# A change to a kernel

A Trainium2 kernel in raw Bass. Each change is traced through the code before it is run; then its result is given, and at the end why.

## The inputs

From the reference program:

~~~python
D_MODEL = 1024
BATCH = 1
SEQ = 1024
DEPTH = 1
DEC_BATCH = 8
DEC_SEQ = 1
PAST_LEN = 8192
PAGE_SIZE = 128
D_MIX = D_MODEL
ATTN_WIDTH = D_MIX // 2
S5_WIDTH = D_MIX - ATTN_WIDTH
HEAD_DIM = 64
V_DIM = 2 * HEAD_DIM
N_HEADS = ATTN_WIDTH // V_DIM
ROT_DIM = HEAD_DIM // 4
ROPE_THETA = 500000.0
Q_BLOCK = 128
S5_GROUP = 16
S5_GROUPS = S5_WIDTH // S5_GROUP
S5_STATE = 64
N_GROUPS_MOE = 4
EXP_PER_GROUP = 8
N_EXPERTS = N_GROUPS_MOE * EXP_PER_GROUP
TOP_K_IN_GROUP = 2
D_EXPERT = D_MODEL // 4
PROJ_COLS = 2 * N_HEADS * HEAD_DIM * 2 + N_HEADS * V_DIM + S5_WIDTH
EPS = 1e-5
NEG_INF = -1e30
kernel_name = "hymba_diffattn_s5_hmoe_step"
~~~

The reference program's inputs, by name, type and shape:

~~~text
x_prompt: float32 [1, 1024, 1024]
x_sample: float32 [8, 1, 1024]
cache_k: float32 [1, 640, 128, 8, 64]
cache_v: float32 [1, 640, 128, 4, 128]
state_s5_re: float32 [1, 8, 32, 64]
state_s5_im: float32 [1, 8, 32, 64]
page_table: int32 [8, 64]
ln1_g: float32 [1, 1024]
w_in: float32 [1, 1024, 2048]
lambda_q1: float32 [1, 64]
lambda_k1: float32 [1, 64]
lambda_q2: float32 [1, 64]
lambda_k2: float32 [1, 64]
subln_g: float32 [1, 128]
s5_a_re: float32 [1, 32, 64]
s5_a_im: float32 [1, 32, 64]
s5_log_dt: float32 [1, 32]
s5_b_re: float32 [1, 32, 64, 16]
s5_b_im: float32 [1, 32, 64, 16]
s5_c_re: float32 [1, 32, 16, 64]
s5_c_im: float32 [1, 32, 16, 64]
s5_d: float32 [1, 512]
w_glu: float32 [1, 512, 512]
b_glu: float32 [1, 512]
w_out: float32 [1, 1024, 1024]
ln2_g: float32 [1, 1024]
w_router_group: float32 [1, 1024, 4]
b_router_group: float32 [1, 4]
w_router_expert: float32 [1, 4, 1024, 8]
b_router_expert: float32 [1, 4, 8]
w_gate: float32 [1, 32, 1024, 256]
w_up: float32 [1, 32, 1024, 256]
w_down: float32 [1, 32, 256, 1024]
ln_f_g: float32 [1024]
~~~

## The kernel

This version passes the check below. Parts that the changes do not touch are left out, as marked.

~~~python
import numpy as np
import concourse.bass as bass
from concourse import mybir
from contextlib import ExitStack
SEQ, NB, D = 1024, 8, 1024
TT = SEQ + NB
KD = D // 128
NT = SEQ // 128
H, HD, VD = 4, 64, 128
QKW = 2 * H * HD
PROJ = 4 * QKW
NPAGE, PG = 64, 128
# ... lines 13 to 19 left out
NROT = 8
# ... lines 21 to 27 left out
NE, EG, NG = 32, 8, 4
DE = D // 4
CAP = 128 - NB
MAXT = 52
# ... lines 32 to 40 left out
C_I8, C_I32, C_THR, C_TOK, C_VAL, C_TI = 688, 696, 728, 737, 746, 755
C_NH = C_TI + 128
C_END = C_NH + 1
# ... lines 44 to 68 left out
def streams():
# ... lines 70 to 109 left out
    S, C, T, O = [], [], [], []
# ... lines 111 to 145 left out
    fin += [(("pick1",), 0.0, [(("r", NT - 1), 0.5)]), (("pick2",), 0.0, [(("pick1",), 5.0)]),
            (("rank",), 3.1, [(("pick2",), 5.0)]), (("rt0",), 0.0, [(("rank",), 0.5)]), (("rt1",), 0.0, [(("rt0",), 9.0)]),
# ... lines 148 to 155 left out
def make_plan():
# ... lines 157 to 170 left out
    while True:
        heads = []
        for rank, k in enumerate(lists):
            if at[k] < len(lists[k]):
                unit, cost, after = lists[k][at[k]]
                if all(x in end for x, _ in after):
# ... lines 177 to 180 left out
                    heads.append((ready, rank, k))
# ... lines 182 to 184 left out
        ready, rank, k = min(soon, key=lambda x: x[1]) if soon else min(heads)
# ... lines 186 to 218 left out
def hymba_step(nc, io):
    f32, i32, u32 = mybir.dt.float32, mybir.dt.int32, mybir.dt.uint32
    ALU, ACT, AX = mybir.AluOpType, mybir.ActivationFunctionType, mybir.AxisListType.X
    MUL, ADD, SUB, MAX, MIN = ALU.mult, ALU.add, ALU.subtract, ALU.max, ALU.min
# ... lines 223 to 232 left out
    with ctx:
        def sb(name, shape, dt=f32):
            return ctx.enter_context(nc.sbuf_tensor(name, shape, dt))
        def sem(name):
            return ctx.enter_context(nc.semaphore(name))
        consts = sb("consts", [128, C_END])
        ident, ones = consts[:, C_ID:C_ID + 128], consts[:, C_ONE:C_ONE + 128]
        causal = consts[:, C_MASK:C_MASK + 128]
# ... lines 241 to 259 left out
        st = sb("st", [128, 32])
        arena = sb("arena", [128, 29304])
# ... lines 262 to 267 left out
        kT = region(0, H * SEQ, "p (h n) -> p h n", h=H)
        sq = region(0, 2 * TT, "p (s n) -> p s n", s=2)
        sumrow = region(2 * TT, TT)[0:1]
        diag = region(D, SEQ, "p (i n) -> p i n", i=NT)
# ... lines 272 to 280 left out
        rep = region(21632, SEQ)
        du = region(22656, QKW)[0:NB]
        ustage = [region(b, SEQ, "p (s c) -> p s c", s=CH) for b in (23808, 24896)]
# ... lines 284 to 314 left out
        x1 = region(0, (NT + 1) * D, "p (t n) -> p t n", t=NT + 1)
# ... lines 316 to 322 left out
        ids = sb("ids", [128, MAXT], u32)
        dst = sb("dst", [128, MAXT], u32)
        idc = sb("idc", [128, 8], u32)
        rows = sb("rows", [NB, 2], u32)
        wts = sb("wts", [128, 2, NT + 1])
        plan_t = sb("plan_t", [1, MAXT + 2], i32)
        R = [region(b, SEQ, "p (t n) -> p t n", t=NT) for b in (21504, 22528)]
        TO = [region(b, NT * MAXT, "p (t n) -> p t n", t=NT) for b in (23552, 23968)]
# ... lines 331 to 333 left out
        WX = [region(21504, 6144), ringf[:, 0:6144], region(9216, 6144), xmf[:, 0:6144]]
        Wgu = [w[:, 0:4096].rearrange("p (k n) -> p k n", k=KD) for w in WX]
        Wdn = [w[:, 4096:6144].rearrange("p (k n) -> p k n", k=2) for w in WX]
        hg = [qpad[:, :, :, :].rearrange("p h b n -> p (h b n)"), ringf[:, 6144:7168]]
        hgT = [x.rearrange("p (k n) -> p k n", k=KD) for x in (region(28280, 1024), xmf[:, 6144:7168])]
# ... lines 339 to 346 stand in the diff
        WA = ctx.enter_context(nc.psum_tensor("WA", [128, 512 * BANKS], f32))
        W = [WA[:, 1024 * i:1024 * i + 1024] for i in range(3)]
        ps_full = [sem(f"ps_full{i}") for i in range(BANKS)]
        ps_free = [sem(f"ps_free{i}") for i in range(BANKS)]
        s_cst, s_lamv, s_lam = sem("s_cst"), sem("s_lamv"), sem("s_lam")
        s_wk = [sem(f"s_wk{k}") for k in range(KD)]
        s_xk = [sem(f"s_xk{k}") for k in range(KD)]
        s_pg = [sem(f"s_pg{k}") for k in range(RING // QP)]
        s_pgfree = sem("s_pgfree")
        s_tab = sem("s_tab")
        s_sq, s_sqread, s_xg, s_rstd, s_rep = sem("s_sq"), sem("s_sqread"), sem("s_xg"), sem("s_rstd"), sem("s_rep")
        s_dq, s_drope, s_dst, s_qbd = sem("s_dq"), sem("s_drope"), sem("s_dst"), sem("s_qbd")
        s_u = sem("s_u")
        s_k, s_q, s_v, s_kr, s_qr, s_kT, s_qT = (sem(x) for x in (
            "s_k", "s_q", "s_v", "s_kr", "s_qr", "s_kT", "s_qT"))
        s_kst = [sem(f"s_kst{n}") for n in range(2)]
        s_vst = sem("s_vst")
        s_mx, s_exp, s_comb, s_ATs, s_att = sem("s_mx"), sem("s_exp"), sem("s_comb"), sem("s_ATs"), sem("s_att")
        s_ms, s_rs = sem("s_ms"), sem("s_rs")
        s_mix = sem("s_mix")
        s_score, s_evac, s_nk, s_m1, s_mT, s_mrep, s_mb, s_nb, s_pexp = (sem(x) for x in (
            "s_score", "s_evac", "s_nk", "s_m1", "s_mT", "s_mrep", "s_mb", "s_nb", "s_pexp"))
        s_l, s_lP, s_ptw, s_pv, s_o4, s_aP, s_ad, s_ad2, s_dmix = (sem(x) for x in (
            "s_l", "s_lP", "s_ptw", "s_pv", "s_o4", "s_aP", "s_ad", "s_ad2", "s_dmix"))
        s_ust = [sem(f"s_ust{n}") for n in range(2)]
        s_dve5, s_act5, s_ld5, s_uz, s_u5, s_Td, s_h0, s_dk = (sem(x) for x in (
            "s_dve5", "s_act5", "s_ld5", "s_uz", "s_u5", "s_Td", "s_h0", "s_dk"))
        s_pA, s_pB, s_pt5, s_ks, s_Xs, s_scan, s_sqy, s_gx, s_g5, s_y5, s_yst = (sem(x) for x in (
            "s_pA", "s_pB", "s_pt5", "s_ks", "s_Xs", "s_scan", "s_sqy", "s_gx", "s_g5", "s_y5", "s_yst"))
        s_zt, s_mix2, s_wl, s_wo, s_x1 = (sem(x) for x in ("s_zt", "s_mix2", "s_wl", "s_wo", "s_x1"))
        s_xo, s_sq2, s_h2, s_h2T = (sem(x) for x in (
            "s_xo", "s_sq2", "s_h2", "s_h2T"))
        s_hst = [sem(f"s_hst{n}") for n in range(2)]
        s_fx = sem("s_fx")
        s_rexp, s_rex2, s_oh, s_lst, s_route = (sem(x) for x in ("s_rexp", "s_rex2", "s_oh", "s_lst", "s_route"))
        m_w = [sem(f"m_w{n}") for n in range(4)]
        m_hg = [sem(f"m_hg{n}") for n in range(2)]
        m_st = [sem(f"m_st{n}") for n in range(2)]
        m_sd = [sem(f"m_sd{n}") for n in range(2)]
        m_T, m_hT, m_gu, m_th, m_he, m_heT, m_heS, m_y, m_ys = (sem(x) for x in (
# ... lines 387 to 393 stand in the diff
            p, n = SPOT[key][0:2]
            return WA[:, 512 * p:512 * p + 512 * n]
        def filled(*key):
            return ps_full[SPOT[key][0]], SPOT[key][2]
        def full_sem(*key):
            return ps_full[SPOT[key][0]]
        def free_sem(*key):
            return ps_free[SPOT[key][0]]
# ... lines 402 to 410 left out
        def _(sp):
            sp.dma_start(ptab[:, :], io["page_table"]).then_inc(s_tab, 16)
            for k in range(KD):
                sp.dma_start(xm[:, k, :], io["xT"][k, :, :]).then_inc(s_xk[k], 16)
                for n, w in enumerate((w_q, w_k, w_v, w_u)):
                    sp.dma_start(w[:, k, :], io["w_in"][n, k, :, :]).then_inc(s_wk[k], 16)
            sp.wait_ge(s_tab, 16)
            page_regs = [ctx.enter_context(sp.register(f"page{j}")) for j in range(GRP)]
            def eight(cache, first, unit, half):
                sp.load(page_regs, ptab[0:1, bass.ds(first, GRP)])
                pages = [sp.snap(x, min_val=0, max_val=POOL - 1) for x in page_regs]
                for n, j in enumerate((0, 2, 4, 6, 1, 3, 5, 7)):
                    if n % QP == 0:
                        sp.wait_ge(s_pgfree, unit * PARTS + (n // QP + 1))
                    sp.dma_start(ring[:, GRP * half + j, :], cache[bass.ds(pages[j], 1), :, :]
                                 .rearrange("a p n -> p (a n)")).then_inc(s_pg[PARTS * half + n // QP], 16)
            with sp.Fori(0, NPASS) as x:
                with sp.Fori(0, TURNS) as t:
# ... lines 429 to 432 left out
                with sp.Fori(0, SPP) as y:
                    with sp.Fori(0, TURNS) as t:
# ... lines 435 to 437 left out
            def weights(e, v):
                sp.dma_start(Wgu[v], io["w_gu"][e, :, :, :].rearrange("a p k n -> p (a k) n")).then_inc(m_w[v], 16)
                sp.dma_start(Wdn[v], io["w_dn"][e, :, :, :].rearrange("a p k n -> p (a k) n")).then_inc(m_w[v], 16)
            sp.wait_ge(s_route, 1)
            weights(slice(0, 1), 0)
            sp.wait_ge(s_pgfree, RING // QP + NB * 2 * NPAGE // QP)
            weights(slice(1, 2), 1)
            sp.wait_ge(*filled("o", NT))
            weights(slice(2, 3), 2)
            weights(slice(3, 4), 3)
            n4 = sp.value_load(plan_t[0:1, MAXT:MAXT + 1], min_val=NE // 4, max_val=MAXT // 4)
            with sp.Fori(1, n4) as q:
                for v in range(4):
# ... lines 451 to 462 stand in the diff
                    sp.dma_start(io["y_s"], x1[0:NB, NT, :]).then_inc(f_st, 16)
            sp.wait_ge(f_st, 16 * (NT + 1))
        @block.gpsimd
        def _(gp):
            gp.dma_start(consts[:, :], io["consts"]).then_inc(s_cst, 16)
# ... lines 468 to 479 left out
            def root(x, key):
                gp.wait_ge(s_ms, POW[key] + 1)
                gp.tensor_tensor(x, x, consts[0:x.shape[0], C_NH:C_NH + 1].to_broadcast(list(x.shape)), ALU.pow).then_inc(s_rs, 1)
            def O(i, h):
                if h == H - 1:
                    root(st[:, 24:28], ("O", i, h))
            def dout():
                root(st[0:32, 30:31], ("dout",))
# ... lines 488 to 550 left out
            def ld1():
                gp.wait_ge(s_yst, 16 * (CH + 1) * NQ)
                for n in range(NQ):
                    gp.dma_start(yT[:, n, 0:SEQ], io["y5_scratch"][n, :, :, :].rearrange("p s c -> p (s c)"))\
                        .then_inc(s_wl, 16)
                    gp.dma_start(yT[:, n, SEQ:TT], io["ys_scratch"][n, :, :]).then_inc(s_wl, 16)
# ... lines 557 to 560 left out
            def ld3():
# ... lines 562 to 566 left out
                for i in range(NT):
                    gp.dma_start(x1[:, i, :], io["x_p"][i, :, :]).then_inc(s_x1, 16)
                gp.dma_start(x1[0:NB, NT, :], io["x_s"]).then_inc(s_x1, 16)
            def hn(i):
                root(st[:, 28 + i % 2:29 + i % 2], ("hn", i))
# ... lines 572 to 575 left out
            def gather(q, v):
                gp.indirect_dma_start(hg[v % 2][0:CAP, :], None, io["h2_scratch"],
                                      bass.IndirectOffsetOnAxis(ap=idc[0:CAP, v:v + 1], axis=0))\
                    .then_inc(m_hg[v % 2], 16)
            def scatter(q, v):
                gp.wait_ge(m_ys, 4 * q + (v + 1))
                gp.dma_start(io["y_dec"][bass.ds(4 * NB * q + NB * v, NB), :], yb[v % 2][CAP:128, :]).then_inc(m_sd[v % 2], 16)
                gp.indirect_dma_start(io["y_scratch"], bass.IndirectOffsetOnAxis(ap=idc[0:CAP, 4 + v:5 + v], axis=0),
                                      yb[v % 2][0:CAP, :], None).then_inc(m_st[v % 2], 16)
# ... lines 585 to 601 left out
                gather(0, v)
            n3 = gp.value_load(plan_t[0:1, MAXT + 1:MAXT + 2], min_val=NE // 4 - 1, max_val=MAXT // 4 - 1)
            with gp.Fori(0, n3) as q:
                for v in range(4):
                    scatter(q, v)
                    gather(q + 1, v)
# ... lines 608 to 623 stand in the diff
                gp.wait_ge(s_ust[n], 32)
                gp.wait_ge(s_hst[n], 16 * (NT // 2))
                gp.wait_ge(s_kst[n], 16 * (NT // 2))
            gp.wait_ge(s_vst, 16 * NT)
        @block.scalar
        def _(act):
            def stats():
                for k in range(KD):
                    act.wait_ge(s_xk[k], 16)
                    if k >= 2:
                        act.wait_ge(s_sqread, k - 1)
                    act.activation(sq[:, k % 2, :], xm[:, k, :], ACT.Square).then_inc(s_sq, 1)
            def dqkv():
                act.wait_ge(*filled("dp"))
                for n, out in enumerate((qk[0:NB, 0:QKW], qk[0:NB, QKW:2 * QKW], dv[:, :], du)):
                    act.activation(out, slot("dp")[32 * n:32 * n + NB, 0:QKW], ACT.Copy)
                act.drain().then_inc(free_sem("dp"), 1)
                act.drain().then_inc(s_dq, 1)
            def dprep():
                act.wait_ge(*filled("rep"))
                act.activation(rep, slot("rep")[:, :], ACT.Copy).then_inc(s_rep, 1)
                act.drain().then_inc(free_sem("rep"), 1)
            def k(i, f):
# ... lines 647 to 657 left out
                act.drain().then_inc(free_sem("k", i), 1)
            def kt(i):
# ... lines 660 to 664 left out
                act.drain().then_inc(free_sem("kT", i), 1)
            def v(i, f):
# ... lines 667 to 671 left out
                act.drain().then_inc(free_sem("v", i), 1)
            def q(i, f):
# ... lines 674 to 682 left out
                act.drain().then_inc(free_sem("q", i), 1)
            def qt(i):
# ... lines 685 to 688 left out
                act.drain().then_inc(free_sem("qT", i), 1)
            def S(i, h):
# ... lines 691 to 695 left out
                for c in range(2):
                    act.wait_ge(s_mx, 2 * n + c + 1)
                    act.activation(P[:, n % 2, c, 0:w], slot("S", i, h, c)[:, 0:w], ACT.Exp,
                                   bias=st[:, 4 * (n % 2) + c:4 * (n % 2) + c + 1], scale=HD ** -0.5,
                                   accum_out=st[:, 4 * (n % 2) + 2 + c:4 * (n % 2) + 3 + c])
                    act.drain().then_inc(free_sem("S", i, h, c), 1)
                    act.drain().then_inc(s_exp, 1)
            def T(i, h):
# ... lines 704 to 706 left out
                act.drain().then_inc(free_sem("AT", i, h), 1)
            def ot(i):
# ... lines 709 to 712 left out
                act.drain().then_inc(free_sem("oT", i), 1)
# ... lines 714 to 722 left out
            def m3(x):
                act.wait_ge(s_nb, x + 1)
                act.activation(sall[:, :, :], sall[:, :, :], ACT.Exp, bias=mrow[:, 1:2], scale=HD ** -0.5,
                               accum_out=mrow[:, 2:3])
                act.activation(snew[:, :], snew[:, :], ACT.Exp, bias=mrow[:, 1:2], scale=HD ** -0.5,
                               accum_out=mrow[:, 3:4])
                act.drain().then_inc(s_pexp, 1)
            def pt(x):
                for n in range(4):
                    act.wait_ge(*filled("PT", x, n))
                    act.activation(sall[:, n, :], slot("PT", x, n)[:, :], ACT.Copy)
                    act.drain().then_inc(free_sem("PT", x, n), 1)
                act.wait_ge(*filled("PTn", x))
                act.activation(ptn[:, :], slot("PTn", x)[0:NB, 0:128], ACT.Copy)
                act.drain().then_inc(free_sem("PTn", x), 1)
                act.drain().then_inc(s_ptw, 1)
            def s5a():
# ... lines 740 to 744 left out
                act.activation(r8, sm5[:, 1, :], ACT.Exp, scale=float(CH)).then_inc(s_act5, 1)
            def bP(n):
                act.wait_ge(*filled("pt", n))
                act.activation(PT5.rearrange("p m j q -> p (m j q)"), slot("pt", n)[:, :], ACT.Copy).then_inc(s_pt5, 1)
                act.drain().then_inc(free_sem("pt", n), 1)
            def bK(n):
# ... lines 751 to 756 left out
                act.drain().then_inc(free_sem("kk", n), 1)
            def bX(n, j):
# ... lines 759 to 761 left out
                act.drain().then_inc(free_sem("X", n, j), 1)
            def bY(n, y):
                act.wait_ge(*filled("Y", n, y))
                act.activation(ytile(y), ypsum(n, y), ACT.Square, scale=float(np.sqrt(0.044715))).then_inc(s_sqy, 1)
# ... lines 766 to 768 left out
            def glu(n, a):
# ... lines 770 to 780 left out
                act.drain().then_inc(free_sem("z", n, a), 1)
                act.drain().then_inc(s_zt, 1)
            def hn(i):
# ... lines 784 to 788 left out
                act.activation(h2[0:r, i % 2, :], x1[0:r, i, :], ACT.Square,
                               accum_out=st[0:r, 28 + i % 2:29 + i % 2]).then_inc(s_sq2, 1)
# ... lines 791 to 811 left out
            def store(q, v, first=False):
                act.wait_ge(m_y, 4 * q + (v + 1))
                if not (first and v < 2):
                    act.wait_ge(m_st[v % 2], 32 * q + 16 * (v // 2))
                    act.wait_ge(m_sd[v % 2], 32 * q + 16 * (v // 2))
                act.activation(yb[v % 2], W[1][:, :], ACT.Copy).then_inc(m_ys, 1)
            def step(q, v, first=False, last=False):
# ... lines 819 to 824 stand in the diff
            n3 = act.value_load(plan_t[0:1, MAXT + 1:MAXT + 2], min_val=NE // 4 - 1, max_val=MAXT // 4 - 1)
            tanh(0, 0)
            for v in range(4):
                step(0, v, first=True)
                if v == 2:
                    pick_last()
            with act.Fori(1, n3) as q:
                for v in range(4):
                    step(q, v)
            for v in range(4):
                step(n3, v, last=True)
            for n in range(2):
# ... lines 837 to 844 stand in the diff
        def _(dve):
            def root(key):
                dve.drain().then_inc(s_ms, 1)
                dve.wait_ge(s_rs, POW[key] + 1)
            def mean_sq(out, in_, n):
                dve.tensor_scalar(out, in_, 1.0 / n, EPS, MUL, ADD)
            def root_wait(key):
                dve.wait_ge(s_rs, POW[key] + 1)
            def rotate(x, rows, tile):
                a = x.shape[-1] // HD
                v = x.rearrange("p (g d) -> p g d", d=HD)
                x1, x2 = v[:, :, 0:NROT], v[:, :, NROT:2 * NROT]
# ... lines 857 to 859 left out
                dve.tensor_tensor(t[0], x1, cos, MUL)
                dve.tensor_tensor(t[1], x2, sin, MUL)
                dve.tensor_tensor(t[2], x2, cos, MUL)
                dve.tensor_tensor(t[3], x1, sin, MUL)
                dve.drain()
                dve.tensor_tensor(x1, t[0], t[1], SUB)
                dve.tensor_tensor(x2, t[2], t[3], ADD)
                dve.drain()
            def lam():
# ... lines 869 to 876 left out
                dve.tensor_tensor(lamt[:, 4:5], lamt[:, 3:4], lamt[:, 2:3], SUB)
# ... lines 878 to 880 left out
            def stats():
# ... lines 882 to 887 left out
                dve.tensor_copy(sumrow[:, 0:SEQ], slot("ss")[0:1, :])
                dve.tensor_copy(sumrow[:, SEQ:TT], SC[0:1, 0:NB])
                dve.drain().then_inc(s_row, 1)
                dve.drain().then_inc(free_sem("ss"), 1)
                dve.memset(rstd[:, NT:NT + 1], 1.0)
                dve.scalar_tensor_tensor(wmap[:, 0:SPP, :].rearrange("p y h -> p (y h)"), consts[:, C_M1:C_M1 + SPP * H],
                                         lamt[:, 7:8], consts[:, C_M0:C_M0 + SPP * H], MUL, ADD)
# ... lines 895 to 901 left out
                dve.memset(st[:, :], 1.0)
# ... lines 903 to 916 left out
            def dprep():
# ... lines 918 to 927 left out
                dve.drain().then_inc(free_sem("dqt"), 1)
                dve.drain().then_inc(s_qbd, 1)
            def u(n, a, f):
# ... lines 931 to 940 left out
                dve.drain().then_inc(free_sem("u", n, a), 1)
# ... lines 942 to 951 left out
            def S(i, h):
                n, w = H * i + h, 128 * (i + 1)
                for c in range(2):
# ... lines 955 to 958 left out
                    dve.reduce_max(st[:, 8 + c:9 + c], S[:, 0:w], AX)
                    dve.drain()
                    dve.tensor_scalar(st[:, 4 * (n % 2) + c:4 * (n % 2) + c + 1], st[:, 8 + c:9 + c],
                                      -HD ** -0.5, None, MUL)
                    dve.drain().then_inc(s_mx, 1)
            def C(i, h):
                n, w = H * i + h, 128 * (i + 1)
                dve.wait_ge(s_exp, 2 * n + 2)
                l0, l1 = (st[:, 4 * (n % 2) + 2 + c:4 * (n % 2) + 3 + c] for c in range(2))
                r0, r1, cf = (st[:, 16 + 4 * (n % 2) + c:17 + 4 * (n % 2) + c] for c in range(3))
# ... lines 969 to 976 left out
            def O(i, h):
# ... lines 978 to 982 left out
                dve.tensor_scalar(o, slot("O", i, h)[:, 0:VD], st[:, 16 + 4 * (n % 2):17 + 4 * (n % 2)], None, MUL)
                dve.drain().then_inc(free_sem("O", i, h), 1)
                dve.tensor_tensor(rtf[:, 0:128], o, o, MUL)
                dve.drain()
                dve.reduce_sum(st[:, 24 + h:25 + h], rtf[:, 0:128], AX)
                dve.drain()
                if h == H - 1:
                    mean_sq(st[:, 24:28], st[:, 24:28], VD)
                    dve.drain().then_inc(s_ms, 1)
            def AN(i):
                root_wait(("O", i, H - 1))
                a = att.rearrange("p (h d) -> p h d", h=H)
                dve.tensor_tensor(a, a, st[:, 24:28].unsqueeze(2).to_broadcast([128, H, VD]), MUL)
                dve.drain().then_inc(s_att, 1)
            def m1(x):
# ... lines 998 to 1002 left out
                dve.tensor_tensor(snew[0:32, :], nkP, consts[0:32, C_NEG + NB * x:C_NEG + NB * x + NB], ADD)
# ... lines 1004 to 1038 left out
            def dout():
# ... lines 1040 to 1042 left out
                mean_sq(st[0:32, 30:31], slot("dss")[0:32, 0:1], VD)
                dve.drain().then_inc(s_ms, 1)
                dve.drain().then_inc(free_sem("dss"), 1)
            def dout2():
                root_wait(("dout",))
                dve.tensor_scalar(dg32, consts[0:32, C_ID:C_ID + 32], st[0:32, 30:31], None, MUL)
# ... lines 1049 to 1051 left out
                dve.drain().then_inc(free_sem("drep"), 1)
                dve.drain()
                dve.tensor_scalar(xm[:, 0:H, SEQ:TT], aD2[:, :, :], colw[:, 2 * KD:2 * KD + 1], None, MUL)
                dve.drain().then_inc(s_dmix, 1)
            def cmul(out, a, b, t, neg_im=False):
# ... lines 1057 to 1061 left out
                dve.tensor_tensor(out[0], out[0], t[0], SUB)
                if neg_im:
                    dve.scalar_tensor_tensor(out[1], out[1], -1.0, t[1], MUL, SUB)
# ... lines 1065 to 1182 left out
            def bH(n):
# ... lines 1184 to 1194 left out
                dve.tensor_tensor(X[0], B, X[0], SUB)
# ... lines 1196 to 1207 left out
                dve.tensor_tensor(X[0], X[0], A, SUB)
# ... lines 1209 to 1224 left out
            def bG(n, y):
                dve.wait_ge(s_g5, 2 * n + y + 1)
                dve.scalar_tensor_tensor(ytile(y), ytile(y), 1.0, ypsum(n, y), ADD, MUL).then_inc(s_y5, 1)
                dve.drain().then_inc(free_sem("Y", n, y), 1)
            def glu(n, a):
# ... lines 1230 to 1232 left out
                if n < 4:
                    out = xm[:, 4 + n, 0:SEQ].rearrange("p (c s) -> p s c", s=CH)[:, 4 * a:4 * a + 4, :]
                    y = yT[:, n, 512 * a:512 * a + 512].rearrange("p (s c) -> p s c", s=4)
                    t3 = t.rearrange("p (s c) -> p s c", s=4)
                else:
                    t = t[:, 0:4 * NB]
                    out, y, t3 = xm[:, 4:8, SEQ:TT], yT[:, :, SEQ:TT], t.rearrange("p (k b) -> p k b", k=4)
# ... lines 1240 to 1243 left out
            def out_(i, a=1, f=1):
# ... lines 1245 to 1247 left out
                if i < NT:
                    dve.wait_ge(*filled("o", i, a))
                    q = x1[:, i, 512 * a:512 * a + 512]
                    dve.tensor_tensor(q, q, slot("o", i, a)[:, :], ADD)
                    dve.drain().then_inc(free_sem("o", i, a), 1)
                else:
                    dve.wait_ge(*filled("o", i))
                    for c in range(4):
                        q = x1[0:NB, NT, 256 * c:256 * c + 256]
                        dve.tensor_tensor(q, q, slot("o", i)[32 * c:32 * c + NB, 0:256], ADD)
                    dve.drain().then_inc(free_sem("o", i), 1)
                if a == 1:
                    dve.drain().then_inc(s_xo, 1)
            def hn(i):
                dve.wait_ge(s_sq2, i + 1)
                mean_sq(st[:, 28 + i % 2:29 + i % 2], st[:, 28 + i % 2:29 + i % 2], D)
                dve.drain().then_inc(s_ms, 1)
            def hs(i):
                r = 128 if i < NT else NB
                root_wait(("hn", i))
                dve.tensor_scalar(h2[0:r, i % 2, :], x1[0:r, i, :], st[0:r, 28 + i % 2:29 + i % 2], None, MUL)
                dve.drain().then_inc(s_h2, 1)
            def hT(i):
                r = 128 if i < NT else NB
                dve.wait_ge(*filled("hT", i))
                if i == NT:
                    last = [x[:, :, CAP:128] for x in hgT]
                    dve.tensor_tensor(last[0], slot("hT", i)[:, :].rearrange("p (k n) -> p k n", k=KD)[:, :, 0:r],
                                      colw[:, KD:2 * KD].unsqueeze(2).to_broadcast([128, KD, r]), MUL)
                    dve.drain().then_inc(free_sem("hT", i), 1)
# ... lines 1278 to 1284 left out
                dve.drain().then_inc(free_sem("hT", i), 1)
                dve.drain().then_inc(s_h2T, 1)
            def r_(i):
# ... lines 1288 to 1290 left out
                dve.drain().then_inc(free_sem("r", i), 1)
# ... lines 1292 to 1297 left out
            T9, EQ = NT + 1, ALU.is_equal
            ex = rtf[:, 0:5 * T9].rearrange("p (t n) -> p t n", t=T9)
            over, incl, B, zero = (rtf[:, 64 + 32 * a:96 + 32 * a] for a in range(4))
            big, cmp_, iota = region(25184, 288), region(25472, (MAXT - NE) * NE), region(26112, MAXT)
            big8, OH8 = region(28056, 32), [region(28088 + 32 * c, 32) for c in range(2)]
            f9, gtop, gsum, t1, t2 = (small(T9) for _ in range(5))
            v4, ghot = small(T9, NG), small(T9, NG)
            el, v8, hot1, hot2 = (small(T9, EG) for _ in range(4))
            def wide(x, n, t=T9):
                return x.unsqueeze(2).to_broadcast([128, t, n])
            def row(c, n, t=T9):
                return consts[:, c:c + n].unsqueeze(1).to_broadcast([128, t, n])
            def first_max(x, n, top, v, hot, low):
# ... lines 1311 to 1313 left out
                dve.tensor_tensor(v, x, wide(top, n, m), EQ)
                dve.drain()
                dve.scalar_tensor_tensor(v, v, -8.0, row(C_I8, n, m), MUL, ADD)
# ... lines 1317 to 1319 left out
                dve.tensor_tensor(hot, v, wide(low, n, m), EQ)
                dve.drain()
            def pick_a(lo, hi):
# ... lines 1323 to 1325 left out
                first_max(gl, NG, gtop[:, t], v4[:, t, :], ghot[:, t, :], f9[:, t])
                dve.tensor_tensor(ex[:, t, 0:NG], gl, wide(gtop[:, t], NG, m), SUB)
                b4 = (big[:, 0:256] if lo == 0 else big8).rearrange("p (t g e) -> p t g e", t=m, g=NG)
                dve.tensor_tensor(b4, els, ghot[:, t, :].unsqueeze(3).to_broadcast([128, m, NG, EG]), MUL)
# ... lines 1330 to 1332 left out
                first_max(el[:, t, :], EG, t1[:, t], v8[:, t, :], hot1[:, t, :], f9[:, t])
            def pick_b(lo, hi):
# ... lines 1335 to 1338 left out
                dve.tensor_tensor(ex[:, t, NG], t2[:, t], t1[:, t], SUB)
                dve.drain().then_inc(s_rexp, 1)
                gh4 = ghot[:, t, :].unsqueeze(3).to_broadcast([128, m, NG, EG])
                for c, hot in enumerate((hot1, hot2)):
# ... lines 1343 to 1345 left out
            def pick_w(lo, hi):
# ... lines 1347 to 1349 left out
                dve.tensor_scalar(t1[:, t], ex[:, t, NG], 1.0, None, ADD)
                dve.drain()
                dve.tensor_tensor(gsum[:, t], gsum[:, t], t1[:, t], MUL)
                dve.drain()
                dve.reciprocal(wts[:, 0, t], gsum[:, t])
                dve.drain()
                dve.tensor_tensor(wts[:, 1, t], wts[:, 0, t], ex[:, t, NG], MUL)
# ... lines 1357 to 1359 left out
            def pick2():
# ... lines 1361 to 1367 left out
                dve.tensor_tensor(iota, row(C_TI, MAXT, 1)[:, 0, :], consts[:, C_TOK:C_TOK + 1].to_broadcast([128, MAXT]), ADD)
                dve.drain()
                dve.scalar_tensor_tensor(iota, row(C_TI, MAXT, 1)[:, 0, :], 127.0, iota, MUL, ADD)
                dve.drain()
                dve.tensor_scalar(iota, iota, float(2 * SEQ + 1), None, ADD)
            def pick_rows():
                for c in range(2):
                    dve.tensor_tensor(big8, OH8[c], consts[:, C_I32:C_I32 + NE], MUL)
                    dve.drain()
                    dve.reduce_sum(f9[:, NT:T9], big8, AX)
                    dve.drain()
                    dve.scalar_tensor_tensor(rows[:, c:c + 1], f9[0:NB, NT:T9], float(NB), consts[0:NB, C_TOK:C_TOK + 1], MUL, ADD)
                    dve.drain()
                dve.drain().then_inc(s_lst, 1)
# ... lines 1382 to 1388 stand in the diff
                    dve.drain()
                    dve.reduce_sum(out, big3, AX)
                    dve.drain()
                dve.tensor_tensor(c8t, wide(r8t, EG, NT), thr.to_broadcast([128, NT, EG]), ALU.is_ge)
# ... lines 1393 to 1411 stand in the diff
                total = slot("rank")[:, 256:288]
                c8 = big[:, 0:256].rearrange("p (e m) -> p e m", m=EG)
                dve.tensor_tensor(c8, total.unsqueeze(2).to_broadcast([128, NE, EG]), thr.to_broadcast([128, NE, EG]),
                                  ALU.is_gt)
                dve.drain()
                dve.reduce_sum(over, c8, AX)
                dve.drain()
                dve.tensor_tensor_scan(incl, zero, over, 0.0, ADD, ADD)
                dve.drain()
                dve.scalar_tensor_tensor(B, incl, float(NE - 1), over, ADD, SUB)
# ... lines 1422 to 1433 stand in the diff
                cm = cmp_.rearrange("p (k e) -> p k e", k=X)[0:1]
                te = rtf[0:1, 256:256 + MAXT + 2]
                n5 = X // 4
                dve.tensor_tensor(cm, incl[0:1, :].unsqueeze(1).to_broadcast([1, X, NE]), k16, ALU.is_le)
                dve.tensor_copy(te[:, 0:NE], consts[0:1, C_I32:C_I32 + NE])
                dve.tensor_scalar(zero[0:1, 0:n5], consts[0:1, C_I8:C_I8 + n5], 4.0, None, MUL)
                dve.drain()
                dve.reduce_sum(te[:, NE:MAXT], cm, AX)
                dve.tensor_tensor(zero[0:1, 8:8 + n5], incl[0:1, NE - 1:NE].to_broadcast([1, n5]), zero[0:1, 0:n5], ALU.is_gt)
                dve.drain()
                dve.tensor_scalar(te[:, NE:MAXT], te[:, NE:MAXT], float(NE - 1), None, MIN)
                dve.reduce_sum(te[:, MAXT:MAXT + 1], zero[0:1, 8:8 + n5], AX)
                dve.drain()
                dve.tensor_scalar(te[:, MAXT + 1:], te[:, MAXT:MAXT + 1], float(NE // 4 - 1), None, ADD)
                dve.tensor_scalar(te[:, MAXT:MAXT + 1], te[:, MAXT:MAXT + 1], float(NE // 4), None, ADD)
# ... lines 1449 to 1451 left out
                got, e52, d52 = slot("ids")[:, 0:MAXT], big[:, 0:MAXT], big[:, 64:64 + MAXT]
                dve.scalar_tensor_tensor(e52, got, 0.0, iota, EQ, MUL)
# ... lines 1454 to 1456 left out
                dve.tensor_scalar(e52, d52, float(SEQ), -float(SEQ), ALU.is_ge, MUL)
                dve.tensor_copy(dst[:, :], d52)
                dve.drain()
                dve.tensor_tensor(e52, e52, d52, ADD)
                dve.drain()
                dve.tensor_scalar(ids[:, :], e52, float(SEQ - 1), None, MIN)
# ... lines 1463 to 1468 stand in the diff
                                  .rearrange("p (k n) -> p k n", k=KD)[:, :, 0:CAP],
                                  colw[:, KD:2 * KD].unsqueeze(2).to_broadcast([128, KD, CAP]), MUL).then_inc(m_hT, 1)
            def turn0():
                scale(0, 0, slot("t0"))
                dve.drain().then_inc(free_sem("t0"), 1)
# ... lines 1474 to 1491 left out
            n3 = dve.value_load(plan_t[0:1, MAXT + 1:MAXT + 2], min_val=NE // 4 - 1, max_val=MAXT // 4 - 1)
# ... lines 1493 to 1504 left out
            with dve.Fori(1, n3) as q:
                for v in range(4):
                    silu(q, v)
                    scale(q, v + 2)
            for v in range(4):
# ... lines 1510 to 1539 stand in the diff
        @block.tensor
        def _(pe):
            def mm(out, lhsT, rhs, first=True, last=True, **kw):
                return pe.matmul(out, lhsT, rhs, start=first, stop=last, **kw)
            def stats():
                pe.nop().then_inc(s_pgfree, RING // QP)
                pe.wait_ge(s_cst, 96)
                for k in range(KD):
                    pe.wait_ge(s_sq, k + 1)
                    for out, c0, c1 in ((slot("ss")[:, 0:512], 0, 512), (slot("ss")[:, 512:SEQ], 512, SEQ),
                                        (SC[:, 0:NB], SEQ, TT)):
# ... lines 1551 to 1553 left out
                pe.nop().then_inc(full_sem("ss"), 1)
                pe.wait_ge(s_row, 1)
                for t in range(NT + 1):
                    cols = sumrow[:, 128 * t:128 * t + 128] if t < NT else sumrow[:, SEQ:TT]
# ... lines 1558 to 1560 left out
            def dqkv():
                pe.wait_ge(s_xg, KD)
                vacant(pe, "dp")
                for k in range(KD):
                    pe.wait_ge(s_wk[k], 64)
                    for n, w in enumerate((w_q, w_k, w_v, w_u)):
                        last = mm(slot("dp")[32 * n:32 * n + NB, 0:512], xm[:, k, SEQ:TT], w[:, k, :], k == 0, k == KD - 1)
# ... lines 1568 to 1623 left out
                    last.then_inc(full_sem("S", i, h, c), 1)
# ... lines 1625 to 1647 left out
            def landed(x, unit, half, p):
                pe.wait_ge(s_pg[PARTS * half + p], 16 * QP * (SPP * UPB * x + unit // 2 + 1))
            def K(x, t, g, y, p):
# ... lines 1651 to 1655 left out
                landed(x, 2 * SPP * t + SPP * g + y, y % 2, p)
# ... lines 1657 to 1668 left out
                pe.nop().then_inc(s_pgfree, 1)
# ... lines 1670 to 1681 left out
            def pt(x):
                pe.wait_ge(s_pexp, x + 1)
                for n in range(4):
# ... lines 1685 to 1689 left out
                    if n == 0:
                        pe.wait_ge(s_l, 2 * x + 1)
                        mm(lP, consts[:, C_SUM:C_SUM + 128], mrow[:, 2:3]).then_inc(s_lP, 1)
                vacant(pe, "PTn", x)
                pe.transpose(slot("PTn", x)[0:NB, 0:128], snew[:, :], ident).then_inc(full_sem("PTn", x), 1)
            def Vv(x, y, r, g, p):
# ... lines 1696 to 1703 left out
                landed(x, SPP * UPB + UPB * y + 2 * r + g, g, p)
# ... lines 1705 to 1735 left out
            def bK(n):
                pe.wait_ge(s_pB, n + 1)
                vacant(pe, "kk", n)
                for j in range(JQ):
                    for e in range(2):
                        p = slice(64 * e, 64 * e + 64)
                        c = 512 * e + 128 * j
                        for m, C in enumerate((CLr, CLn)):
# ... lines 1744 to 1824 left out
            def rank_():
                pe.wait_ge(s_oh, 1)
                vacant(pe, "rank")
                rank = slot("rank")[:, 0:288]
# ... lines 1829 to 1834 left out
                last.then_inc(full_sem("rank"), 1)
# ... lines 1836 to 1851 left out
            def turn0():
# ... lines 1853 to 1855 left out
                pe.nop().then_inc(full_sem("t0"), 1)
# ... lines 1857 to 1899 left out
            n3 = pe.value_load(plan_t[0:1, MAXT + 1:MAXT + 2], min_val=NE // 4 - 1, max_val=MAXT // 4 - 1)
# ... lines 1901 to 1943 left out
def layout(x):
# ... lines 1945 to 1952 left out
    consts, rope = constants()
# ... lines 1954 to 1988 left out
    io = {k[3:]: nc.dram_tensor(k, v.shape, mybir.dt.from_np(v.dtype), kind="ExternalInput").ap()
          for k, v in arrays.items()}
    for k, shape in OUTS.items():
        io[k] = nc.dram_tensor(f"out_{k}", shape, mybir.dt.float32, kind="ExternalOutput").ap()
    for k, shape in SCRATCH.items():
        io[k] = nc.dram_tensor(k, shape, mybir.dt.float32, kind="Internal").ap()
# ... lines 1995 to 2004 left out
~~~

## The check

Each version is built for the chip and then run in the instruction-level simulator with its race detector on. The run must end, and the outputs must be finite and agree with the reference within bounds. A version can fail by a data race, a semaphore race, a deadlock, NaN or inf, wrong values, a read of memory that it has not written, or a refusal by the build. The simulator fills memory that was never written with NaN and refuses most reads of bytes that still belong to an earlier tile.

## Change 1, to the kernel above

~~~diff
--- before.py
+++ after.py
@@ -339,8 +339,9 @@
         yb = [region(15360 + 1024 * s, 1024) for s in range(2)]
         tg, he, heT_ = ([region(17408 + 512 * a + 256 * s, 256) for s in range(2)] for a in range(3))
         lnf = region(19456, D)
-        yg = [[w[:, 2048 * s + 1024 * c:2048 * s + 1024 * c + 1024] for c in range(2)]
-              for w in (WX[2], WX[0], WX[3]) for s in range(3)]
+        yrow = [[w[:, 1024 * s:1024 * s + 1024] for w in ws for s in range(6)] for ws in ((WX[0], WX[1]), (WX[2], WX[3]))]
+        yg = [[yrow[c][i] for c in range(2)] for i in range(NT)] + [yrow[1][NT:NT + 2]]
+        FIN = [NT] + list(range(NT))
         SC = ctx.enter_context(nc.psum_tensor("SC", [128, 512], f32))
         OD = ctx.enter_context(nc.psum_tensor("OD", [128, 512], f32))
         nkP, mxT, mbP, lP = OD[0:32, 0:NB], OD[0:1, 128:256], OD[:, 256:257], OD[:, 257:258]
@@ -387,7 +388,7 @@
             "m_T", "m_hT", "m_gu", "m_th", "m_he", "m_heT", "m_heS", "m_y", "m_ys"))
         s_stored = sem("s_stored")
         s_row, s_col = sem("s_row"), sem("s_col")
-        f_g = s_xk + [sem("f_gd")]
+        f_g, f_g0 = s_xk + [sem("f_gd")], s_wk
         f_gf, f_x, f_sq, f_ms, f_rs, f_out, f_st = (sem(x) for x in (
             "f_gf", "f_x", "f_sq", "f_ms", "f_rs", "f_out", "f_st"))
         def slot(*key):
@@ -451,12 +452,12 @@
                     e = sp.value_load(plan_t[0:1, bass.ds(4 * q + v, 1)], min_val=0, max_val=NE - 1)
                     sp.wait_ge(m_y, 4 * q + (v - 3))
                     weights(bass.ds(e, 1), v)
-            sp.wait_ge(s_stored, 1)
-            for i in range(NT):
-                for c in range(2):
-                    sp.dma_start(yg[i][c], io["y_scratch"][SEQ * c + 128 * i:SEQ * c + 128 * i + 128, :]).then_inc(f_g[i], 16)
-            for i in range(NT + 1):
-                sp.wait_ge(f_out, i + 1)
+            for c, landed in enumerate((f_g0, f_g)):
+                sp.wait_ge(s_stored, c + 1)
+                for i in range(NT):
+                    sp.dma_start(yg[i][c], io["y_scratch"][SEQ * c + 128 * i:SEQ * c + 128 * i + 128, :]).then_inc(landed[i], 16)
+            for n, i in enumerate(FIN):
+                sp.wait_ge(f_out, n + 1)
                 if i < NT:
                     sp.dma_start(io["y_p"][i, :, :], x1[:, i, :]).then_inc(f_st, 16)
                 else:
@@ -608,16 +609,16 @@
             for v in range(4):
                 scatter(n3, v)
             gp.wait_ge(s_lst, 3)
-            gp.wait_ge(s_stored, 1)
+            gp.wait_ge(s_stored, 2)
             for c in range(2):
                 gp.indirect_dma_start(yg[NT][c][0:NB, :], None, io["y_dec"][0:NE * NB, :],
                                       bass.IndirectOffsetOnAxis(ap=rows[0:NB, c:c + 1], axis=0)).then_inc(f_g[NT], 16)
-            def inv_rms(i):
-                gp.wait_ge(f_ms, i + 1)
+            def inv_rms(n, i):
+                gp.wait_ge(f_ms, n + 1)
                 x = st[:, i:i + 1]
                 gp.tensor_tensor(x, x, consts[:, C_NH:C_NH + 1], ALU.pow).then_inc(f_rs, 1)
-            for i in range(NT + 1):
-                inv_rms(i)
+            for n, i in enumerate(FIN):
+                inv_rms(n, i)
             gp.wait_ge(s_dst, 48)
             gp.wait_ge(s_fx, 32 * NQ)
             for n in range(2):
@@ -819,6 +820,10 @@
                 turned(q, v)
                 if not (last and v == 3):
                     tanh(q, v + 1)
+                else:
+                    act.wait_ge(m_st[1], 32 * n3 + 16)
+                    act.wait_ge(m_st[0], 32 * n4)
+                    act.nop().then_inc(s_stored, 1)
                 store(q, v, first)
             act.wait_ge(s_route, 1)
             n4 = act.value_load(plan_t[0:1, MAXT:MAXT + 1], min_val=NE // 4, max_val=MAXT // 4)
@@ -837,8 +842,8 @@
                 act.wait_ge(m_st[n], 32 * n4)
                 act.wait_ge(m_sd[n], 32 * n4)
             act.nop().then_inc(s_stored, 1)
-            for i in range(NT + 1):
-                act.wait_ge(f_x, i + 1)
+            for n, i in enumerate(FIN):
+                act.wait_ge(f_x, n + 1)
                 r = 128 if i < NT else NB
                 act.activation(yb[i % 2][0:r, :], x1[0:r, i, :], ACT.Square, accum_out=st[0:r, i:i + 1]).then_inc(f_sq, 1)
         @block.vector
@@ -1382,7 +1387,8 @@
             r8t, q8t, e8t, b8t, g8t = (x[:, 0:NT] for x in (f9, gtop, gsum, t1, t2))
             c8t, big3 = v8[:, 0:NT, :], big[:, 0:256].rearrange("p (t e) -> p t e", t=NT)
             thr = consts[:, C_THR + 1:C_THR + 9].unsqueeze(1)
-            def ranked(c, last_r):
+            tile_, row_, swap = [ghot[:, 0:NT, c] for c in range(2)], [ghot[:, 0:NT, 2 + c] for c in range(2)], v4[:, 0:NT, 0]
+            def ranked(c):
                 rank = slot("rank")[:, 0:256].rearrange("p (t e) -> p t e", t=NT)
                 for src, out in ((rank, r8t), (row(C_I32, NE, NT), e8t), (B.unsqueeze(1).to_broadcast([128, NT, NE]), b8t)):
                     dve.tensor_tensor(big3, OH[c], src, MUL)
@@ -1393,19 +1399,30 @@
                 dve.drain()
                 dve.reduce_sum(q8t, c8t, AX)
                 dve.drain()
-                dve.scalar_tensor_tensor(r8t, q8t, -float(CAP), r8t, MUL, ADD)
+                dve.scalar_tensor_tensor(row_[c], q8t, -float(CAP), r8t, MUL, ADD)
                 dve.tensor_scalar(g8t, q8t, 0.0, None, ALU.is_gt)
                 dve.tensor_tensor(e8t, e8t, q8t, ADD)
                 dve.drain()
                 dve.tensor_tensor(g8t, g8t, b8t, MUL)
                 dve.drain()
-                dve.tensor_tensor(e8t, e8t, g8t, ADD)
-                dve.drain()
-                dve.tensor_tensor(TO[c], row(C_TI, MAXT, NT), wide(e8t, MAXT, NT), EQ)
-                dve.tensor_scalar(g8t, consts[:, C_TOK:C_TOK + NT], float(SEQ * c + 1), None, ADD)
+                dve.tensor_tensor(tile_[c], e8t, g8t, ADD)
+                dve.drain()
+            def listed(c):
+                dve.tensor_tensor(TO[c], row(C_TI, MAXT, NT), wide(tile_[c], MAXT, NT), EQ)
+                dve.scalar_tensor_tensor(g8t, swap, float(SEQ - 2 * SEQ * c), consts[:, C_TOK:C_TOK + NT], MUL, ADD)
+                dve.drain()
+                dve.tensor_scalar(g8t, g8t, float(SEQ * c + 1), None, ADD)
                 dve.drain()
                 dve.tensor_tensor(TO[c], TO[c], wide(g8t, MAXT, NT), MUL)
-                dve.tensor_tensor(R[c], row(C_TI, 128, NT), wide(r8t, 128, NT), EQ)
+                dve.tensor_tensor(R[c], row(C_TI, 128, NT), wide(row_[c], 128, NT), EQ)
+                dve.drain()
+            def swapped():
+                dve.tensor_tensor(t1[:, 0:NT], wts[:, 1, 0:NT], wts[:, 0, 0:NT], SUB)
+                dve.drain()
+                dve.tensor_tensor(t1[:, 0:NT], t1[:, 0:NT], swap, MUL)
+                dve.drain()
+                dve.tensor_tensor(wts[:, 0, 0:NT], wts[:, 0, 0:NT], t1[:, 0:NT], ADD)
+                dve.tensor_tensor(wts[:, 1, 0:NT], wts[:, 1, 0:NT], t1[:, 0:NT], SUB)
                 dve.drain()
             def rt0():
                 dve.wait_ge(*filled("rank"))
@@ -1422,12 +1439,15 @@
                 dve.drain()
                 dve.tensor_tensor(B, B, consts[:, C_I32:C_I32 + NE], SUB)
                 dve.drain()
-                ranked(0, None)
+                ranked(0)
+                ranked(1)
+                dve.tensor_tensor(swap, tile_[0], tile_[1], ALU.is_gt)
+                dve.drain().then_inc(free_sem("rank"), 1)
+                listed(0)
                 dve.drain().then_inc(s_lst, 1)
             def rt1():
-                ranked(1, None)
+                listed(1)
                 dve.drain().then_inc(s_lst, 1)
-                dve.drain().then_inc(free_sem("rank"), 1)
             def lists():
                 X = MAXT - NE
                 k16 = consts[0:1, C_TI:C_TI + X].unsqueeze(2).to_broadcast([1, X, NE])
@@ -1463,6 +1483,7 @@
                 dve.drain().then_inc(free_sem("ids"), 1)
                 dve.tensor_copy(idc[:, 0:4], ids[:, 0:4])
                 dve.drain().then_inc(s_route, 1)
+                swapped()
             def scale(q, v, src=None):
                 dve.wait_ge(m_T, 4 * q + (v + 1))
                 dve.tensor_tensor(hgT[v % 2][:, :, 0:CAP], (W[0] if src is None else src)[:, :]
@@ -1510,30 +1531,37 @@
                 silu(n3, v, more=False)
                 if v < 2:
                     scale(n3, v + 2)
+            def weighted(i, c):
+                r = 128 if i < NT else NB
+                dve.scalar_tensor_tensor(x1[0:r, i, :], yg[i][c][0:r, :], wts[0:r, c, i:i + 1], x1[0:r, i, :], MUL, ADD)
+                dve.drain()
             def combine(i):
-                r = 128 if i < NT else NB
-                dve.wait_ge(f_g[i], 32 + (16 if i < NT else 0))
-                for c in range(2):
-                    dve.scalar_tensor_tensor(x1[0:r, i, :], yg[i][c][0:r, :], wts[0:r, c, i:i + 1],
-                                             x1[0:r, i, :], MUL, ADD)
-                    dve.drain()
+                dve.wait_ge(f_g[i], 32)
+                if i == NT:
+                    weighted(i, 0)
+                weighted(i, 1)
                 dve.drain().then_inc(f_x, 1)
-            def mean(i):
-                dve.wait_ge(f_sq, i + 1)
+            def mean(n):
+                i = FIN[n]
+                dve.wait_ge(f_sq, n + 1)
                 mean_sq(st[:, i:i + 1], st[:, i:i + 1], D)
                 dve.drain().then_inc(f_ms, 1)
-            def normed(i):
+            def normed(n):
+                i = FIN[n]
                 r = 128 if i < NT else NB
-                dve.wait_ge(f_rs, i + 1)
+                dve.wait_ge(f_rs, n + 1)
                 dve.scalar_tensor_tensor(x1[0:r, i, :], x1[0:r, i, :], st[0:r, i:i + 1], lnf[0:r, :], MUL, MUL)\
                     .then_inc(f_out, 1)
+            for i in range(NT):
+                dve.wait_ge(f_g0[i], 80)
+                weighted(i, 0)
             dve.wait_ge(f_gf, 16)
-            for i in range(NT + 1):
+            for n, i in enumerate(FIN):
                 combine(i)
-                if i >= 1:
-                    mean(i - 1)
-                if i >= 2:
-                    normed(i - 2)
+                if n >= 1:
+                    mean(n - 1)
+                if n >= 2:
+                    normed(n - 2)
             mean(NT)
             normed(NT - 1)
             normed(NT)
~~~

### Trace

1. Hunks, in the diff's order.
 - Buffers: `yg` is re-laid. `yrow[0]` lies in WX[0], WX[1] and `yrow[1]` in WX[2], WX[3]. `FIN` = 8,0..7.
 - Semaphores: `f_g0 = s_wk` is reused.
 - SP: two load batches, gated by `s_stored` 1 and 2; outputs go in FIN order.
 - GpSimd: waits for `s_stored` 2; `inv_rms` follows FIN.
 - ACT step: an early `s_stored` increment before the last store. ACT tail: Squares in FIN order.
 - DVE routing: `ranked` is split, results are kept in `ghot` and `v4`, the rank slot is freed earlier, and `swapped()` is new.
 - DVE tail: the choice-0 rows are added first, then choice 1.

2. Layout. Each WX has 6144 words, six rows of 1024. `yg[0..5][0]` fill WX[0], and `yg[6..7][0]` are WX[1] words 0..2047. `yg[0..5][1]` fill WX[2], `yg[6..7][1]` take WX[3] words 0..2047, and `yg[8]` takes WX[3] words 2048..4095. WX[2] is arena 9216..15359, after `x1` (0..9215) and before `yb` (15360). `hg[1]` and `hgT[1]` start at word 6144 of their buffers. Nothing overlaps.

3. Early signal: can its waits be met? At `step(n3, 3, last=True)`, `store(n3, 2)` has already raised `m_ys` to 4·n3+3, so GpSimd can issue scatters 0, 1 and 2 of the last group. Each group gives 32 on each `m_st`. After scatter 2, `m_st[0]` reaches 32·n3+32 = 32·n4, given n4 = n3+1 (the plan adds 8 and 7 to one count). After scatter 1, `m_st[1]` reaches 32·n3+16. Scatter 3 needs the store that follows, so no later DMA can fill either count. Both full counts mean that every earlier scatter has landed. `n4` is assigned before `step` is first called.

4. Are WX[0] and WX[1] free then? Stores 0..2 each waited on `m_y`, so PE has finished tiles 0, 1 and 2 of the last group, and their weight loads came before those matmuls. Tile 3 uses WX[3], which the second batch touches only after `s_stored` 2. SP has already issued all weight loads. The new loads are ordered after the reads.

5. DRAM: SP now reads `y_scratch` rows 0..1023 while scatter (n3,3) may still write. Which rows can that scatter hit? `swap` is 1 where `tile_[0] > tile_[1]`. In `listed(0)` the number is tok + 1024·swap + 1; in `listed(1)` it is tok − 1024·swap + 1025. Thus the lower tile always gets rows 0..1023 and the higher gets 1024..2047. The two experts of a token differ, so the tiles differ, and a lower tile can never be the last one. Padding rows come from `iota`, at 2048 and up by `float(2 * SEQ + 1)` (the 1 is the list's offset), distinct per tile and row. So the last scatter writes only rows ≥ 1024. The bytes are disjoint, and each row that is read has landed.

6. Gather ids: `d52 >= SEQ` subtracts SEQ, so a token number comes back for either half. Weights: t1 = (w1−w0)·swap; w0 + t1 and w1 − t1 exchange the pair exactly where the rows were exchanged. Column NT (decode, through `y_dec` and `rows`) is untouched. The sums stay right.

7. `swapped()` runs after `s_route`, when SP starts to load WX[0] = 21504..27647. Could `t1` or `v4` lie there? The definition of `small` is left out. Decode scratch `big8` and `OH8` sit at 28056..28151, outside WX[0], and `pick_rows` uses `f9`, another `small`, alongside them. All the `small` tiles need 45+72+288 = 405 words, and 27648..28055 holds 408. That fits, but the exact address is not printed; nothing visible puts them under the load. `pick_w` for the prompt tiles must precede; its call is left out, though it uses `gsum` and `t1`, which `ranked` overwrites, and decode works only on column NT.

8. Scratch reuse: `ghot[:, 0:NT, 0..3]` and `v4[:, 0:NT, 0]` are taken after the one-hots exist, since the rank matmuls need them. Decode's `first_max` writes only its own `t`. Within `ranked`, `row_[c]` is written before later drains; `tile_[c]` is drained. `ranked(1)` overwrites `r8t`, but `row_[0]` holds the row computed from it. `listed` drains between both writes of `g8t` and its use. The operands are SBUF fp32 with strided columns, the kind already used by `ex[:, t, NG]`.

9. Rank slot: both `ranked` calls and `total` read it before `free_sem("rank")`; `listed` reads only SBUF. One release is still made. `s_lst` still counts 1, 2, 3.

10. Reused semaphores: `s_wk[k]` gets four weight loads, 64, and PE waits for 64 before any of this; one new load makes 80, as `f_g0[i], 80` asks. `s_xk[i]` has 16 + 16 = 32; `f_gd` has two gathers, 32. `f_g[i], 32` fits all nine.

11. Does DVE block a producer? Its early loop stands after the last `silu(n3, 3)`. ACT's `turned(n3, 3)` and PE's last tile need nothing later from DVE. SP, in order, issues batch one, waits for `s_stored` 2, then batch two. No cycle shows.

12. FIN tail: n=0 combines tile 8; n=1 combines 0 and does mean(0) of tile 8; n=2 combines 1, does mean(1) of tile 0 and normed(0) of tile 8. At n=8: combine 7, mean(7), normed(6); then mean(8), normed(7), normed(8). ACT, GpSimd and SP all count n+1 in FIN order, and `f_out` ends at 9. Each `weighted` drains between its in-place adds, and the `x1` store follows `f_out`.

13. Junk buffer: Squares for i=8 and i=0 are now consecutive, both into `yb[0]`. The wait `f_x >= 2` comes from combine(0), which precedes mean(0), so no semaphore orders the two writes. Is that a race? Both are on ACT, whose queue the Trainium skill states is strict FIFO, and nobody reads these bytes. The kernel already has same-engine overlap without a drain: `te[:, MAXT:MAXT + 1]` is read and then overwritten by consecutive DVE ops. That is write-after-read, not write-after-write, so a small risk stays. The accumulators `st[:, 8]` and `st[:, 0]` are distinct.

14. No certain fault was found. The riskiest new access is the early read of `y_scratch` rows 0..1023 beside the last scatter, closed by `dve.tensor_tensor(swap, tile_[0], tile_[1], ALU.is_gt)` and the `m_st` waits. It would be reported only if an indirect write counted as the whole tensor. The consecutive `yb[0]` writes and the unseen place of `small` are lesser doubts. The forecast is a pass.

Verdict before the run: it passes the check (chance of passing: 77 in 100).

### Result

The version failed with a data race.

~~~text
RaceCondition: Single-core race (core 0)
WRITE(arena) without proper synchronization with prior op WRITE(arena) which is Activation instruction #376, but this WRITE is only synchronized with Activation instructions through #375.
Prior Instruction I-2610 : ACT Activation wait:S[f_x]>=1 out=[dt.float32@arena_set+15360:[[29304, 8], [1, 1024]], dt.float32@st_set+8:[[32, 8], [1, 1]]] in=[dt.float32@arena_set+8192:[[29304, 8], [1, 1024]], 0, 1, 0] func=ActivationFunctionType.Square  update:S[f_sq]++1
Current Instruction I-2612 : ACT Activation wait:S[f_x]>=2 out=[dt.float32@arena_set+15360:[[29304, 128], [1, 1024]], dt.float32@st_set:[[32, 128], [1, 1]]] in=[dt.float32@arena_set:[[29304, 128], [1, 1024]], 0, 1, 0] func=ActivationFunctionType.Square  update:S[f_sq]++1
~~~

## Trying a fix

Step 13 found it: instructions I-2610 and I-2612 are the Squares of tiles 8 and 0, both writing arena+15360, `yb[0]`, and `f_x` >= 2 does not cover Activation #376. The buffer must alternate by position `n` in `FIN`, not by tile number `i`.

~~~diff
--- before.py
+++ after.py
@@ -846,5 +846,5 @@
                 act.wait_ge(f_x, n + 1)
                 r = 128 if i < NT else NB
-                act.activation(yb[i % 2][0:r, :], x1[0:r, i, :], ACT.Square, accum_out=st[0:r, i:i + 1]).then_inc(f_sq, 1)
+                act.activation(yb[n % 2][0:r, :], x1[0:r, i, :], ACT.Square, accum_out=st[0:r, i:i + 1]).then_inc(f_sq, 1)
         @block.vector
         def _(dve):
~~~

Square n now reuses the buffer of Square n-2. Its `f_x` wait is met by the combine that follows `mean(n - 2)`, which waited for `f_sq` >= n-1, so the older write has completed. Both buffers are free after the `m_st` and `m_sd` waits, and no count changes. The race report came after both load batches had fed tile 0, which favours the early reads; the remaining risk is a wrong value or a late fault that this one hid. Chance of passing: 90 in 100.

The patched version passed the check.

The pass confirms that choosing the buffer by position in `FIN` removes the reported race; the patched version was not run on a chip. The patch cures the fault and gives up neither overlap nor any part of the change. "The buffer must alternate by position" is too strong: a wait for `f_sq` 1 before the second Square would also order the writes.

## Why change 1 failed

The deciding rule comes from the race report: two overlapping ACT writes need a wait or an explicit drain that covers the first one's completion, even on one engine.

Before the change, trips two apart shared a buffer. The third Square's wait for `f_x` 3 followed the first `mean`, which had waited for `f_sq` 1.

On a chip no harm follows: in the printed code nothing reads these bytes after the Squares, and `accum_out` goes to distinct columns `st[:, 8]` and `st[:, 0]`. Only the checker objects. The chip was not run.

The trace in hindsight. Step 13 found the exact pair, saw that "no semaphore orders the two writes", and then kept it only as a small risk under a forecast of a pass. It leaned on "Both are on ACT, whose queue the Trainium skill states is strict FIFO, and nobody reads these bytes". Queue order was taken as completion order, and dead data was taken as excusing a check on accesses. The Trainium skill's page "ScalarE: Activation LUTs" itself says back-to-back ACTIVATEs overlap by about 93 ns.

The precedent cited, `te[:, MAXT:MAXT + 1]`, is write-after-read, as the step admitted, so it supported nothing about two writes. The printed code already showed the protection that was lost: the `f_sq` wait in `mean` orders trips two apart, not neighbouring ones.

Step 14 ranked the `y_scratch` read as riskiest; the patched version keeps that read and the unseen `small` placement, and neither was reported. The numbers in steps 3, 7, 10 and 12 recount correctly.

To carry over. When a loop's visiting order changes, recheck every double buffer picked by the old index: consecutive trips may share a slot. Here the checker wanted a completion wait or an explicit drain between overlapping ACT writes, even to bytes nobody reads.
